# A change to a kernel

A Trainium2 kernel in raw Bass. Each change is traced through the code before it is run; then its result is given, and at the end why.

## The inputs

From the reference program:

~~~python
D_MODEL = 1024
BATCH = 1
SEQ = 512
DEPTH = 2
N_META = 16
N_A_LAYERS = DEPTH // 2
N_B_LAYERS = DEPTH - N_A_LAYERS
NORM_EPS = 1e-6
GDN_QK_HEADS = 8
GDN_V_HEADS = 16
GDN_DK = 128
GDN_DV = 128
GDN_CONV = 4
GDN_CHUNK = 64
GDN_QK_W = GDN_QK_HEADS * GDN_DK
GDN_V_W = GDN_V_HEADS * GDN_DV
GDN_CONV_W = 2 * GDN_QK_W + GDN_V_W
GDN_IN_W = GDN_CONV_W + GDN_V_W + 2 * GDN_V_HEADS
MLA_HEADS = 16
MLA_NOPE = 128
MLA_ROPE = 64
MLA_V = 128
MLA_Q_RANK = 256
MLA_KV_RANK = 128
MLA_QK = MLA_NOPE + MLA_ROPE
MLA_V_W = MLA_HEADS * MLA_V
MLA_IN_W = MLA_Q_RANK + MLA_V_W
ROPE_THETA = 10000.0
Q_BLOCK = 128
DEPTH_2 = 1
CTX_LEN = 256
GRID_W = 64
EPS = 1e-6
MIX_WIDTH = D_MODEL
GLA_WIDTH = MIX_WIDTH // 2
DIFF_WIDTH = MIX_WIDTH - GLA_WIDTH
GLA_HEADS = 4
GLA_DV = GLA_WIDTH // GLA_HEADS
GLA_DK = GLA_DV // 2
GLA_QK = GLA_HEADS * GLA_DK
GLA_GATE_RANK = 16
GLA_GATE_NORM = 16.0
GLA_CHUNK = 64
DIFF_HEADS = 4
DIFF_DV = DIFF_WIDTH // DIFF_HEADS
DIFF_DH = DIFF_DV // 2
def setup_inputs(seed=0):
    out = dict(first_inputs(seed))
    for name, value in second_inputs(seed + 1).items():
        if name != "x":
            out[name + "_2"] = value
    return out
def setup_inputs(seed=0):
    import zlib
    import numpy as np
    out = dict(_drawn_inputs(seed))
    spreads = {}
    factors = {'post_norm': 2.68,
     'gdn_out_norm': 2.867,
     'kv_norm': 4.585,
     'kv_latent_norm': 3.91,
     'mla_q_latent_norm': 8.0,
     'ctx_2': 2.813,
     'b_mod_2': 7.285,
     'norm1_g_2': 8.0,
     'gla_gate_up_2': 3.482,
     'gla_gate_bias_2': 8.0,
     'gla_norm_g_2': 8.0,
     'diff_q_norm_g_2': 8.0,
     'diff_k_norm_g_2': 8.0,
     'diff_lambda_q_2': 64.0,
     'diff_lambda_k_2': 8.0,
     'diff_norm_g_2': 64.0,
     'norm2_g_2': 8.0}
    for name, (base, spread) in spreads.items():
        noise = np.random.default_rng([zlib.crc32(name.encode()), seed]).standard_normal(out[name].shape)
        drawn = base * np.exp(spread * noise) if base else spread * noise
        out[name] = __import__('jax').numpy.asarray(drawn.astype(out[name].dtype))
    for name, factor in factors.items():
        out[name] = (out[name] * factor).astype(out[name].dtype)
    return out
~~~

## The kernel

This version passes the check below. Parts that the changes do not touch are left out, as marked.

~~~python
from contextlib import ExitStack
import concourse.bass as bass
import numpy as np
from concourse import mybir
F32 = mybir.dt.float32
ALU = mybir.AluOpType
ACT = mybir.ActivationFunctionType
AX = mybir.AxisListType
P = 128
D = 1024
KD = D // P
SEQ = 512
# ... lines 13 to 28 left out
CTX = 256
TOK2 = CTX + SEQ
FFN = 2816
KF = FFN // P
# ... lines 33 to 38 left out
    at, out = 0, {}
# ... lines 40 to 46 left out
def _tables():
    c = np.zeros((P, CONST_W), np.float32)
    def put(name, a):
        at, n = CONST[name]
# ... lines 51 to 66 left out
    perm = np.zeros((P, P), np.float32)
# ... lines 68 to 133 left out
class Chain:
    def __init__(self, eng, sem):
        self.eng, self.sem, self.base, self.n = eng, sem, 0, 0
    def link(self, ins):
        ins.then_inc(self.sem, 1)
        self.n += 1
        self.eng.wait_ge(self.sem, self.base + self.n)
# ... lines 141 to 144 left out
def two_blocks(nc, t):
    ctx = ExitStack()
    with ctx:
# ... lines 148 to 154 left out
        big = sb("big", KF * SEQ)
# ... lines 156 to 160 left out
        scr = sb("scr", SCR_N)
        PS = ctx.enter_context(nc.psum_tensor("PS", [P, 8, 512], F32))
        def const(name, rows=P):
            at, n = CONST[name]
            return CT[0:rows, at:at + n]
# ... lines 166 to 176 left out
        def col(name, k=0):
            at = VEC_ROWS[name][0] + k
            return COLS[:, at:at + 1]
# ... lines 180 to 182 left out
        eps = const("eps")[:, 0:1]
        eps128 = const("eps")[:, 1:2]
        one = const("eps")[:, 2:3]
        def halves(bank, rows=P):
            return PS[0:rows, bank:bank + 2, 0:HALF]
        def two(ap):
            return ap.rearrange("p (b n) -> p b n", b=2)
# ... lines 190 to 281 left out
        for k_, x_ in enumerate(SIDE):
# ... lines 283 to 314 left out
        def up(name, n):
            return s[name], n + REUSED.get(name, (None, 0))[1] + (name in CREDITED)
# ... lines 317 to 335 left out
        def gemm_out_pe(pe, n, src, banks, early=None, late=None):
            def rows(m, ks):
# ... lines 338 to 452 left out
        for h_ in range(1, MLA_HEADS):
# ... lines 454 to 498 left out
        def mla_pe(pe):
# ... lines 500 to 571 left out
            def score(n, q):
                j = n % 2
                if q == 0:
                    pe.wait_ge(*up("ex", order_no(n, 2)))
                elif n > 0:
                    pe.wait_ge(*up("ex", order_no(n - 1, 0 if q == 2 else q)))
                x = slice(q * P, (q + 1) * P)
                for a_, b_ in (((0, 272), (272, 528)) if q == 3 else ((0, KEYS[q]),)):
                    mm(scores(q)[:, a_:b_], qn_b[j][:, x], kn_b[j][:, a_:b_], start=True, stop=False)
                    ins = mm(scores(q)[:, a_:b_], qr_b[j][:, x], krr[:, a_:b_], start=False, stop=True)
                ins.then_inc(s["sc"], 1)
            def turn(n, q):
# ... lines 584 to 671 left out
            mm(PS[:, 4, 0:SEQ], const("mean_d"), gacc[:, 0:SEQ], start=True, stop=True).then_inc(s["mo_ms"], 1)
        def mla_act(act):
            A = nc.scalar.activation
            chain = Chain(act, s["act_chain2"])
            link = chain.link
            for k in range(KD):
                act.wait_ge(*up("gres", k + 1))
                A(sqm[:, k, :], hT[:, k, :], ACT.Square).then_inc(s["msq"], 1)
            act.wait_ge(*up("mms", 1))
            link(A(two(mrs), halves(6), ACT.Ln, bias=eps))
            A(mrs, mrs, ACT.Exp, scale=-0.5).then_inc(s["mrstd"], 1)
            act.wait_ge(*up("md_mm", 1))
            A(two(lat0), halves(0), ACT.Copy).then_inc(s["lat"], 1)
            A(two(latsq0), halves(0), ACT.Square).then_inc(s["latsq"], 1)
            for k in range(2):
                act.wait_ge(*up("md_mm", 3 + k))
                A(latq[:, k, :], PS[:, 4 + k, :], ACT.Copy).then_inc(s["lat"], 1)
                A(latsqq[:, k, :], PS[:, 4 + k, :], ACT.Square).then_inc(s["latsq"], 1)
            act.wait_ge(*up("krf", 1))
            A(two(krr), halves(2), ACT.Copy).then_inc(s["krr"], 1)
            act.wait_ge(*up("lms", 1))
            A(two(latr0), halves(0), ACT.Ln, bias=eps).then_inc(s["lrl"], 1)
            A(latrq, PS[:, 4, :], ACT.Ln, bias=eps).then_inc(s["lrl"], 1)
            act.wait_ge(*up("lrl", 1))
            A(latr0, latr0, ACT.Exp, scale=-0.5).then_inc(s["lrs"], 1)
            act.wait_ge(*up("lrl", 2))
            A(latrq, latrq, ACT.Exp, scale=-0.5).then_inc(s["lrs"], 1)
# ... lines 699 to 716 left out
            def soft(n, q):
                k = 4 * (n % 2) + q
                act.wait_ge(*up("mx", order_no(n, q)))
                if n > 0:
                    act.wait_ge(*up("tr", 4 * (n - 1) + (4, 3, 2, 3)[q]))
                A(pr_b[q], scores(q), ACT.Exp, bias=nms[:, k:k + 1], scale=MLA_SCALE, accum_out=psum_[:, k:k + 1])\
                    .then_inc(s["ex"], 1)
# ... lines 724 to 756 left out
            def context(m):
# ... lines 758 to 763 left out
                if m == 5:
                    A(sq2[:, :, 0:CTX], ctxT, ACT.Square).then_inc(s["sq2_d"], 1)
            gemm_out_act(act, "m", yq, lambda ap: ap[:, 0:SEQ], lambda b: PS[:, {0: MOUT[0], 2: MOUT[1], 4: 4}[b], :], context)
        def mla_dve(dve):
            V = nc.vector
            chain = Chain(dve, s["dve_chain2"])
            link = chain.link
# ... lines 771 to 779 left out
            V.tensor_tensor(two(krt), halves(2), two(rope), ALU.mult).then_inc(s["krt"], 1)
# ... lines 781 to 833 left out
        dq = scr[:, 3072:5120].rearrange("p (h n) -> p h n", h=4)
        dk = scr[:, 5120:8192].rearrange("p (h n) -> p h n", h=4)
        dv = scr[:, 8192:11264].rearrange("p (t n) -> p t n", t=6)
        T2 = scr[:, 11264:11264 + TAB2_W - MASK_W]
        acos, asin, starts = T2[:, 0:SEQ], T2[:, SEQ:2 * SEQ], T2[:, 2 * SEQ:2 * SEQ + TOK2]
        masks = CT[:, CONST["incl"][0]:CONST["incl"][0] + MASK_W]
        pmask = masks.rearrange("p (k n) -> p k n", n=32)
        mix = big[:, 0:4096].rearrange("p (k n) -> p k n", k=KD)
# ... lines 842 to 855 stand in the diff
        osq = scr[:, 17664:17664 + SEQ]
        keep = scr[:, 18176:18176 + SEQ]
        dst = scr[:, 19200:19400]
        SQ_MAX = 2.0 ** 64 * (1 - 2.0 ** -24)
        Y = scr[:, 8192:11264].rearrange("p (z k n) -> p z k n", z=2, k=2)
        Yt = big[:, 0:3072].rearrange("p (z k n) -> p z k n", z=2, k=2)
# ... lines 862 to 882 left out
        IN_SLOTS = [(1536, 32, "down"), (256, 256, "gk"), (0, 256, "gq"), (512, 256, "gv"), (768, 256, "gv"),
                    (1568, 256, "dq"), (1824, 256, "dq"), (2080, 256, "dk"), (2336, 256, "dk"), (2592, 256, "dv"),
                    (2848, 256, "dv"), (1024, 256, "gr"), (1280, 256, "gr")]
        IN_TILES = []
        seen = {}
        for n_, (_, w_, kind_) in enumerate(IN_SLOTS):
            for m_ in range(6 if kind_ in ("gv", "dv") else max(w_ // P, 1)):
                IN_TILES.append((n_, kind_, m_, seen.get(kind_, 0)))
                if kind_ not in ("gv", "dv"):
                    seen[kind_] = seen.get(kind_, 0) + 1
            if kind_ in ("gv", "dv"):
                seen[kind_] = seen.get(kind_, 0) + 1
        last_tile = [max(k for k, x in enumerate(IN_TILES) if x[0] == n_) for n_ in range(len(IN_SLOTS))]
# ... lines 896 to 942 stand in the diff
        for x_ in ORDER:
            PAIR_USES += {"lam": lambda x: [("lam", 0, "lam_d", 1)], "glog": lambda x: [("glog", x[1], "glog_e", x[1] + 1)],
                      "diag": lambda x: [("diag", 0, "gmask", 1)],
# ... lines 946 to 953 stand in the diff
                if LV[x_[1]][1] < 5:
                    masked_ += 1
                    PAIR_USES[k_] = x_ + ("gmask", masked_)
                else:
                    copied_ += 1
                    PAIR_USES[k_] = x_ + ("gcopy", copied_)
        PAIR_AT = {x_[0:2]: k_ for k_, x_ in enumerate(PAIR_USES)}
        def pair_bank(what, n):
            return 4 + 2 * (PAIR_AT[what, n] % 2)
# ... lines 963 to 965 left out
        def tile_bank(n):
            return 2 * (n % 2) if n < DV0 else 2 + n % 2
        def b2_sp(sp):
            sp.wait_ge(*up("mout", KD))
            sp.wait_ge(*up("mres", KD))
            def in_slot(n):
                at, w, _ = IN_SLOTS[n]
                sp.dma_start(wslot(n % 4, w), w2v[:, :, at:at + w]).then_inc(s["ii%d" % (n % 4)], 16)
# ... lines 974 to 981 stand in the diff
            sp.dma_start(T2, t["tables2"][:, MASK_W:TAB2_W]).then_inc(s["tab2_in"], 16)
            sp.dma_start(masks, t["tables2"][:, 0:MASK_W]).then_inc(s["tab2_in"], 16)
# ... lines 984 to 988 left out
            for n in range(2):
                sp.dma_start(wslot(n, 256), wo[:, :, 256 * n:256 * n + 256]).then_inc(s["wo_in%d" % n], 16)
            for n in range(2):
                sp.wait_ge(*up("wo_mm", 2 * n + 2))
                sp.dma_start(wslot(n, 256), wo[:, :, 256 * (n + 2):256 * (n + 3)]).then_inc(s["wo_in%d" % n], 16)
# ... lines 994 to 1024 left out
        def b2_pe(pe):
# ... lines 1026 to 1030 left out
            def tile(n, ka, kb):
                sl, kind, m, _ = IN_TILES[n]
                w = wslot(sl % 4, IN_SLOTS[sl][1])
                b = tile_bank(n)
                if ka == 0:
                    pe.wait_ge(*up("ii%d" % (sl % 4), 16 * (sl // 4 + 1)))
                    if n >= 2:
                        pe.wait_ge(*up("te", n - 1))
                    if n in MERGE_NEXT:
                        pe.wait_ge(*up("osr", MERGE_NEXT[n]))
                    if n == 21:
                        pe.wait_ge(*up("snap_d", 10))
                for k in range(ka, kb):
                    if n == 0:
                        pe.wait_ge(*up("xm_d", 2 * k + 2))
                    f = dict(start=(k == 0), stop=(k == KD - 1))
                    if kind in ("gv", "dv"):
                        ins = mm(PS[:, b, 0:256], xm[:, k, m * P:(m + 1) * P], w[:, k, :], **f)
# ... lines 1049 to 1057 stand in the diff
            def pair(what, n):
                last = pair_before(what, n)
                if last:
                    pe.wait_ge(*up(*last))
                return pair_bank(what, n)
            def lam():
                b = pair("lam", 0)
                pe.wait_ge(*up("lam_e", 1))
                mm(PS[:, b, 0:1], const("pm", 2), lame, start=True, stop=True).then_inc(s["lam_mm"], 1)
            def glog(j):
# ... lines 1068 to 1074 stand in the diff
                             down[:, h * TOK2 // 2:(h + 1) * TOK2 // 2], start=True, stop=True)
                ins.then_inc(s["glog"], 1)
            def diag():
                b = pair("diag", 0)
                pe.wait_ge(*up("te", 5))
                for u in range(8):
                    k, c = divmod(u, 4)
                    for r in range(2):
                        rows = slice(64 * r, 64 * r + 64)
# ... lines 1084 to 1088 left out
            def lv_b(n):
# ... lines 1090 to 1094 left out
                blocks = [(a, a) for a in range(4)] if l < 5 else \
                    ([(0, 1), (2, 3)] if z == 0 else [(1, 0), (3, 2)]) if l == 5 else ([(0, 1)] if z == 0 else [(1, 0)])
                for u in range(8):
                    for r in range(2):
                        rows = slice(64 * r, 64 * r + 64)
# ... lines 1100 to 1104 left out
            def ktr(z, part):
# ... lines 1106 to 1111 left out
            def gds(z, n):
# ... lines 1113 to 1115 left out
                if n == 0:
                    pe.wait_ge(*up("te", 17))
# ... lines 1118 to 1124 left out
                ins.then_inc(s["gds"], 1)
            def out(h):
# ... lines 1127 to 1132 left out
                rows = slice(64 * r, 64 * r + 64)
# ... lines 1134 to 1139 left out
            def gms():
                for j in range(2):
                    b = pair("gms", j)
                    pe.wait_ge(*up("gla_sq", 2 * j + 2))
                    for i in range(2):
# ... lines 1145 to 1162 stand in the diff
                    pe.wait_ge(*up("te", 25))
                    pe.wait_ge(*up("drope", 8))
                    pe.wait_ge(*up("dnln", 8))
                for c in range(2):
                    if u >= 1:
                        pe.wait_ge(*up("dex", 2 * (u - 1) + c + 1))
                    r = slice(64 * c, 64 * c + 64)
                    for at, to in ((0, 512), (512, TOK2)):
                        ins = mm(scores128(4 * c)[:, at:to], dq[r, h, q * P:(q + 1) * P], dk[r, h, at:to], start=True,
                                 stop=True)
                    ins.then_inc(s["dsc"], 1)
            def turn(u):
# ... lines 1175 to 1181 left out
            def value(u):
                h = u // 4
                pe.wait_ge(*up("dat", u + 1))
                pe.wait_ge(*up("te", 31 if h < 2 else 37))
# ... lines 1186 to 1189 left out
            def merge_a(h):
                pe.wait_ge(*up("osq", h + 1))
                pe.wait_ge(*up("te", MERGE_TE[h]))
                if h >= 1:
                    pe.wait_ge(*up("osr", h))
                mm(PS[:, MERGE_BANK[h], :], ones, osq, start=True, stop=True).then_inc(s["oss"], 1)
            def rows_out(m, ks):
                sl = m // 2
                for k in ks:
                    ins = mm(PS[:, MBANK[m % 4], :], wslot(sl % 2, 256)[:, k, (m % 2) * P:(m % 2 + 1) * P], mix[:, k, :],
# ... lines 1200 to 1214 stand in the diff
            pe.wait_ge(*up("dmerge", 4))
            for m in range(4):
                rows_out(m, range(4, KD))
            for m in range(4, KD):
                pe.wait_ge(*up("wo_in%d" % (m // 2 % 2), 32))
                pe.wait_ge(*up("x1_d", m - 3))
                rows_out(m, range(KD))
            for k in range(KD):
# ... lines 1223 to 1234 stand in the diff
            with pe.Fori(0, KF // 2) as i:
                ffn(i, 0)
                ffn(i, 1)
# ... lines 1238 to 1245 left out
            def turn(i, j):
# ... lines 1247 to 1258 left out
        def b2_act(act):
            A = nc.scalar.activation
            chain = Chain(act, s["act_chain3"])
            link = chain.link
            for k in range(KD):
                act.wait_ge(*up("mres", k + 1))
                A(sq2[:, k, CTX:TOK2], hx[:, k, :], ACT.Square).then_inc(s["sq2_d"], 1)
# ... lines 1266 to 1268 left out
            A(rs2, rs2, ACT.Exp, scale=-0.5).then_inc(s["rs2_d"], 1)
            for k in range(KD):
                for c in range(2):
                    act.wait_ge(*up("mt_d", 2 * k + c + 1))
                    x = slice(CTX, TOK2) if c == 0 else slice(0, CTX)
                    A(xm[:, k, x], mtmp[:, k, x], ACT.Identity, bias=modb[:, MSH1 + k, c:c + 1]).then_inc(s["xm_d"], 1)
            act.wait_ge(*up("lam_s", 1))
            A(lame, lame, ACT.Exp).then_inc(s["lam_e"], 1)
            def tile(n, ka, kb):
                if kb < KD:
                    return
                sl, kind, m, idx = IN_TILES[n]
# ... lines 1281 to 1288 stand in the diff
                elif kind == "gq":
                    ins = A(gq[:, idx, :], PS[:, b, :], ACT.Copy, scale=0.125)
                elif kind == "gr":
                    if n == GR0:
                        act.wait_ge(*up("gfin", 1))
                    ins = A(gr[:, idx, :], PS[:, b, :], ACT.Copy)
                elif kind == "dq":
# ... lines 1296 to 1303 stand in the diff
                b = pair_bank("glog", j)
                act.wait_ge(*up("glog", j + 1))
                A(two(Y[:, z, k, :]), PS[:, b:b + 2, 0:TOK2 // 2], ACT.Identity, bias=gbias[:, j:j + 1]).then_inc(s["glog_e"], 1)
            def sig_a(z):
                act.wait_ge(*up("gabs", z + 1))
                link(A(Yt[:, z], Yt[:, z], ACT.Exp))
                A(Yt[:, z], Yt[:, z], ACT.Ln, bias=one).then_inc(s["gln"], 1)
            def kd_a(z):
                act.wait_ge(*up("gde", 2 * z + 1))
                A(kdd, kdd, ACT.Exp).then_inc(s["gdx"], 1)
                A(gdec[:, z], cum[:, z, :, (P - 1 if z == 0 else 0)::P], ACT.Exp).then_inc(s["gdx"], 1)
                A(qdec[:, z], cum[:, z, :, CTX:TOK2], ACT.Exp).then_inc(s["gdx"], 1)
            def ktr(z, part):
                b = pair_bank("ktr", 2 * z + part)
                act.wait_ge(*up("gktr", 2 * z + part + 1))
                act.wait_ge(*up(*(("gds", 5) if z == 1 else ("gscan", 4))))
                A(knat2[:, 6 * part:6 * part + 6, :].rearrange("p (b u) n -> p b (u n)", b=2), PS[:, b:b + 2, 0:3 * P],
                  ACT.Copy).then_inc(s["knat2_d"], 1)
            def lv_a(n):
                act.wait_ge(*up("gexp_in", n + 1))
                A(Elv[n % 2], Elv[n % 2], ACT.Exp).then_inc(s["gexp"], 1)
            def lv_c(n):
# ... lines 1326 to 1335 left out
            def out(h):
                b = pair_bank("out", h)
                act.wait_ge(*up("gla_o", h + 1))
                A(oG[:, h, :], PS[:, b, :], ACT.Copy)
                A(gsq2[:, h * SEQ:(h + 1) * SEQ], PS[:, b, :], ACT.Square).then_inc(s["gla_sq"], 1)
            def gms():
                for j in range(2):
                    b = pair_bank("gms", j)
                    act.wait_ge(*up("gla_ms", j + 1))
                    A(gsq2[:, 2 * j * SEQ:2 * (j + 1) * SEQ].rearrange("p (b n) -> p b n", b=2), PS[:, b:b + 2, :], ACT.Ln, bias=eps)\
# ... lines 1346 to 1365 stand in the diff
                        act.wait_ge(*up("gla_o", 4))
                    A(E_b[u % 2][c], scores128(4 * c)[:, 0:TOK2], ACT.Exp, bias=dst[:, 4 * (u % 2) + c:4 * (u % 2) + c + 1],
                      scale=0.125, accum_out=dst[:, 8 + 4 * (u % 2) + c:9 + 4 * (u % 2) + c]).then_inc(s["dex"], 1)
            def turn(u):
# ... lines 1370 to 1372 left out
                A(aT_b[u % 2], scores128(6)[:, 0:TOK2], ACT.Copy).then_inc(s["dat"], 1)
            def value(u):
                h, q = divmod(u, 4)
                act.wait_ge(*up("dpv", u + 1))
                A(mix[:, 4 + h, q * P:(q + 1) * P], PS[:, 7, 256:384], ACT.Copy).then_inc(s["doe"], 1)
            def gated():
                act.wait_ge(*up("te", NT_IN))
                A(gr, gr, ACT.Silu).then_inc(s["gsil"], 1)
            def merge_b(h):
                act.wait_ge(*up("oss_d", h + 1))
# ... lines 1383 to 1389 stand in the diff
            for k in range(KD):
                act.wait_ge(*up("x1_d", k + 1))
                A(sq3[:, k, :], hx[:, k, :], ACT.Square).then_inc(s["sq3_d"], 1)
            act.wait_ge(*up("ms3", 1))
            link(A(rs3, PS[:, 6, :], ACT.Ln, bias=eps))
            A(rs3, rs3, ACT.Exp, scale=-0.5).then_inc(s["rs3_d"], 1)
            for k in range(KD):
                act.wait_ge(*up("mt3_d", k + 1))
                A(xm2[:, k, :], mt3[:, k, :], ACT.Identity, bias=modb[:, MSH2 + k, 0:1]).then_inc(s["xm2_d"], 1)
# ... lines 1399 to 1403 left out
            with act.Fori(0, KD // 2) as i:
                for j in range(2):
                    act.wait_ge(*up("xo_tr", i * 2 + j + 1))
                    act.wait_ge(*up("out_st", i * 32))
                    A(ob[j], PS[:, 4 + j, :], ACT.Copy).then_inc(s["ob_d"], 1)
        def b2_dve(dve):
            V = nc.vector
            chain = Chain(dve, s["dve_chain3"])
            link = chain.link
            TT = V.tensor_tensor
            dve.wait_ge(*up("side_ev", SIDES))
            link(TT(modb, modb, cols("bmod").rearrange("p (t o) -> p t o", o=1).broadcast_to([P, 48, 2]), ALU.add))
            link(V.tensor_scalar(A1, modb[:, MSC1:MSC1 + KD, :], 1.0, None, ALU.add))
            link(V.tensor_scalar(A2, modb[:, MSC2:MSC2 + KD, 0], 1.0, None, ALU.add))
            TT(A1, A1, cols("n1g").rearrange("p (t o) -> p t o", o=1).broadcast_to([P, KD, 2]), ALU.mult)
# ... lines 1419 to 1425 stand in the diff
                    x = slice(CTX, TOK2) if c == 0 else slice(0, CTX)
# ... lines 1427 to 1433 stand in the diff
                dve.wait_ge(*up("lam_mm", 1))
                V.tensor_scalar(nlam, PS[:, pair_bank("lam", 0), 0:1], 0.2, -1.0, ALU.add, ALU.mult).then_inc(s["lam_d"], 1)
            def sig_a(z):
                dve.wait_ge(*up("glog_e", 2 * z + 2))
                link(V.tensor_scalar(Yt[:, z], Y[:, z], -1.0, None, ALU.mult))
                TT(Yt[:, z], Yt[:, z], Y[:, z], ALU.min).then_inc(s["gabs"], 1)
            def sig_b(z):
# ... lines 1441 to 1448 left out
            def kd_a(z):
# ... lines 1450 to 1456 left out
            def kd_b(z):
                dve.wait_ge(*up("gdx", 3 * z + 1))
                TT(kdd, kdd, gk, ALU.mult).then_inc(s["kdd_d"], 1)
                dve.wait_ge(*up("gdx", 3 * z + 3))
                TT(qdec[:, z], qdec[:, z], gq, ALU.mult).then_inc(s["gde"], 1)
# ... lines 1462 to 1466 left out
            def lv_a(n):
# ... lines 1468 to 1475 left out
                TT(E[:, :, :, ki, :], ref, cx[:, :, :, ki, :], ALU.subtract).then_inc(s["gexp_in"], 1)
            def lv_b(n):
# ... lines 1478 to 1480 left out
                TT(E[:, :, :, ki, :], E[:, :, :, ki, :], v(gk[:, :, CTX:TOK2])[:, :, :, ki, :], ALU.mult).then_inc(s["gqk"], 1)
# ... lines 1482 to 1485 left out
            def diag():
                dve.wait_ge(*up("gpair", 1))
                masked(pair_bank("diag", 0), 10, ATc).then_inc(s["gmask"], 1)
            def lv_c(n):
# ... lines 1490 to 1493 left out
                masked(pair_bank("lv", n), 5 * z + l, ATt).then_inc(s["gmask"], 1)
                dve.wait_ge(*up("gmask", 5 * z + l + 2))
                link(TT(ATc, ATc, ATt, ALU.add))
            def blocks():
# ... lines 1498 to 1501 left out
            def gds(z, n):
# ... lines 1503 to 1506 left out
                dve.wait_ge(*up("gds", i + 1))
# ... lines 1508 to 1520 left out
            def gms():
                og_ = oG.rearrange("p k n -> p (k n)")
                dve.wait_ge(*up("gla_r", 1))
                V.scalar_tensor_tensor(out=og_, in0=og_, scalar=col("glan"), in1=gsq2, op0=ALU.mult, op1=ALU.mult)\
                    .then_inc(s["gfin"], 1)
            def gated():
                og_ = oG.rearrange("p k n -> p (k n)")
# ... lines 1528 to 1546 stand in the diff
                    link(V.tensor_reduce(m, scores128(4 * c)[:, 0:TOK2], AX.X, ALU.max))
                    V.tensor_scalar(dst[:, 4 * (u % 2) + c:4 * (u % 2) + c + 1], m, -0.125, None, ALU.mult)\
                        .then_inc(s["dmx"], 1)
            def mixture(u):
                dve.wait_ge(*up("dex", 2 * u + 2))
# ... lines 1552 to 1558 left out
                V.scalar_tensor_tensor(out=E_b[u % 2][0], in0=E_b[u % 2][1], scalar=rr[:, 1:2], in1=E_b[u % 2][0],
                                       op0=ALU.mult, op1=ALU.add).then_inc(s["da"], 1)
            def merge_a(h):
                om = mix[:, 4 + h, :]
                dve.wait_ge(*up("doe", 4 * h + 4))
                if h > 0:
                    dve.wait_ge(*up("dmerge", h))
                link(V.tensor_scalar(osq, om, SQ_MAX, -SQ_MAX, ALU.min, ALU.max))
# ... lines 1567 to 1575 stand in the diff
                link(TT(osq, osq, keep, ALU.mult))
                V.scalar_tensor_tensor(out=om, in0=om, scalar=dng, in1=osq, op0=ALU.mult, op1=ALU.mult)\
# ... lines 1578 to 1585 stand in the diff
                dve.wait_ge(*up("wo_mm", m + 1))
                V.scalar_tensor_tensor(out=hx[:, m, :], in0=PS[:, MBANK[m % 4], :], scalar=modb[:, MG1 + m, 0:1],
                                       in1=hx[:, m, :], op0=ALU.mult, op1=ALU.add).then_inc(s["x1_d"], 1)
# ... lines 1589 to 1607 left out
        def _(sp):
# ... lines 1609 to 1679 left out
        def _(pe):
# ... lines 1681 to 1943 left out
        def _(act):
# ... lines 1945 to 2159 left out
        def _(dve):
# ... lines 2161 to 2423 left out
~~~

## The check

Each version is built for the chip and then run in the instruction-level simulator with its race detector on. The run must end, and the outputs must be finite and agree with the reference within bounds. A version can fail by a data race, a semaphore race, a deadlock, NaN or inf, wrong values, a read of memory that it has not written, or a refusal by the build. The simulator fills memory that was never written with NaN and refuses most reads of bytes that still belong to an earlier tile.

## Change 1, to the kernel above

~~~diff
--- before.py
+++ after.py
@@ -842,14 +842,15 @@
         gr = big[:, 4096:6144].rearrange("p (k n) -> p k n", k=4)
         gq = big[:, 6144:7168].rearrange("p (k n) -> p k n", k=2)
         gk = big[:, 7168:8704].rearrange("p (k n) -> p k n", k=2)
-        down = big[0:32, 8704:9472]
-        gup = big[0:32, 9472:9984].rearrange("p (z n) -> p z n", z=2)
+        down = big[:, 8704:9472]
+        gup = big[:, 9472:9984].rearrange("p (z n) -> p z n", z=2)
         gbias = vecs[:, 2 * P:2 * P + 4]
         lamq, lamk, lamp = big[0:2, 9988:10052], big[0:2, 10052:10116], big[0:2, 10116:10180]
         lame = big[0:2, 10180:10181]
-        q2_b = [scr[:, 9728 + k * TOK2:9728 + (k + 1) * TOK2] for k in range(2)]
-        tiles8 = [(dq[:, k, :], q2_b[k % 2][:, 0:SEQ], SEQ, "dqn") for k in range(4)] + \
-                 [(dk[:, k, :], q2_b[k % 2], TOK2, "dkn") for k in range(4)]
+        q2_b = [big[:, 2048:2048 + TOK2], big[:, 2048 + TOK2:2048 + 2 * TOK2], big[:, 4096:4096 + TOK2],
+                big[:, 4096 + TOK2:4096 + 2 * TOK2]]
+        tiles8 = [(dq[:, k, :], big[:, 2048 + k * SEQ:2048 + (k + 1) * SEQ], SEQ, "dqn") for k in range(4)] + \
+                 [(dk[:, k, :], q2_b[k], TOK2, "dkn") for k in range(4)]
         rtmp = const("ropeq")[:, 0:SEQ]
         E_b = [[scr[:, 13056 + (2 * b + c) * TOK2:13056 + (2 * b + c + 1) * TOK2] for c in range(2)] for b in range(2)]
         aT_b = [scr[:, 16128 + b * TOK2:16128 + (b + 1) * TOK2] for b in range(2)]
@@ -896,47 +897,57 @@
         NT_IN = len(IN_TILES)
         LV = [(z_, l_) for z_ in range(2) for l_ in range(7)]
         DV0, GR0 = 25, 37
-        ORDER = [("tile", 0, 0, KD), ("tile", 1, 0, KD), ("glog", 0), ("glog", 1), ("glog", 2), ("glog", 3),
-                 ("tile", 2, 0, KD), ("lam",), ("sig_a", 0), ("sig_a", 1), ("tile", 3, 0, KD), ("sig_b", 0), ("kd_a", 0),
-                 ("tile", 4, 0, KD), ("sig_b", 1), ("diag",)]
+        ORDER = [("tile", 0, 0, KD), ("tile", 1, 0, 4), ("glog", 0), ("glog", 1), ("sig_a", 0), ("tile", 1, 4, 8), ("glog", 2),
+                 ("glog", 3), ("sig_a", 1), ("tile", 2, 0, KD), ("sig_b", 0), ("tile", 3, 0, KD), ("kd_a", 0),
+                 ("tile", 4, 0, KD), ("lv_a", 0), ("sig_b", 1), ("diag",)]
         for n_ in range(16):
-            if n_ < 14:
+            if 1 <= n_ < 14:
                 ORDER += [("lv_a", n_)]
             if 1 <= n_ < 15:
                 ORDER += [("lv_b", n_ - 1)]
             if n_ < 12:
                 ORDER += [("tile", 5 + n_, 0, KD)]
             else:
-                ORDER += [("tile", 17 + (n_ - 12) // 2, 4 * (n_ % 2), 4 * (n_ % 2) + 4)]
-            ORDER += {0: [("kd_b", 0)], 1: [("ktr", 0, 0), ("ktr", 0, 1)], 3: [("kd_a", 1)], 5: [("kd_b", 1)],
-                      12: [("gds", 0, 0)], 13: [("gds", 0, 1)], 14: [("gds", 0, 2)], 15: [("gds", 0, 3)]}.get(n_, [])
+                ORDER += [("gds", 0, n_ - 12), ("tile", 17 + (n_ - 12) // 2, 4 * (n_ % 2), 4 * (n_ % 2) + 4)]
+            ORDER += {0: [("kd_b", 0)], 1: [("ktr", 0, 0), ("ktr", 0, 1)], 3: [("kd_a", 1)], 5: [("kd_b", 1)]}.get(n_, [])
             if n_ >= 2:
                 ORDER += [("lv_c", n_ - 2)]
-        ORDER += [("tile", 19, 0, 4), ("gds", 0, 4), ("blocks",), ("tile", 19, 4, 8), ("ktr", 1, 0), ("ktr", 1, 1),
-                  ("tile", 20, 0, 4), ("gds", 1, 0), ("gds", 1, 1), ("tile", 20, 4, 8), ("gds", 1, 2), ("gds", 1, 3),
-                  ("gds", 1, 4), ("tile", 21, 0, KD), ("out", 0), ("out", 1), ("out", 2), ("out", 3), ("tile", 22, 0, KD),
-                  ("gms",)]
-        for n_, tile_ in enumerate(((23, 0, 4), (23, 4, 8), (24, 0, 4), (24, 4, 8), (25, 0, 8), (26, 0, 8), (27, 0, 8))):
-            ORDER += [("tile",) + tile_, ("norm_a", n_)] + ([("norm_b", n_ - 1)] if n_ else [])
-        ORDER += [("norm_a", 7), ("norm_b", 6), ("norm_b", 7), ("tile", 28, 0, 8), ("score", 0), ("tile", 29, 0, 8),
-                  ("tile", 30, 0, 8)]
+        ORDER += [("gds", 0, 4), ("sq", 0), ("tile", 19, 0, 4), ("blocks",), ("ktr", 1, 0), ("ktr", 1, 1), ("tile", 19, 4, 8),
+                  ("lam",), ("ms", 0), ("gds", 1, 0), ("tile", 20, 0, 4), ("ln", 0), ("gds", 1, 1), ("gds", 1, 2),
+                  ("tile", 20, 4, 8), ("nx", 0), ("gds", 1, 3), ("gds", 1, 4), ("sq", 1), ("tile", 21, 0, 4), ("perm", 0),
+                  ("out", 0), ("out", 1), ("ms", 1), ("ln", 1), ("tile", 21, 4, 8), ("out", 2), ("out", 3), ("nx", 1),
+                  ("tile", 22, 0, 4), ("perm", 1), ("gms",), ("tile", 22, 4, 8), ("sq", 2), ("tile", 23, 0, 4), ("ms", 2),
+                  ("ln", 2), ("tile", 23, 4, 8), ("nx", 2), ("tile", 24, 0, 4), ("perm", 2), ("tile", 24, 4, 8), ("sq", 3),
+                  ("tile", 25, 0, 8), ("ms", 3), ("ln", 3), ("tile", 26, 0, 8), ("nx", 3), ("tile", 27, 0, 8), ("perm", 3),
+                  ("tile", 28, 0, 8), ("score", 0), ("soft", 0), ("tile", 29, 0, 8), ("tile", 30, 0, 8)]
         halves_ = [("tile", 31 + k_ // 2, 4 * (k_ % 2), 4 * (k_ % 2) + 4) for k_ in range(20)]
-        upto_ = [3 * u_ // 2 for u_ in range(9)] + [14, 15, 16, 18, 19, 20, 20, 20]
+        upto_ = [3 * u_ // 2 for u_ in range(9)] + [14, 15, 16, 17, 18, 19, 20, 20]
         for u_ in range(16):
             h_ = halves_[upto_[u_]:upto_[u_ + 1]]
             if u_ < 15:
                 ORDER += [("score", u_ + 1)]
-            ORDER += h_[:1] + [("mixture", u_), ("turn", u_)] + h_[1:]
+            ORDER += [("mixture", u_), ("turn", u_)]
+            if u_ < 15:
+                ORDER += [("soft", u_ + 1)]
+            if u_ % 4 == 2 and u_ > 4:
+                ORDER += [("merge_c", u_ // 4 - 1)]
+            ORDER += h_[:1] + [("value", u_)] + h_[1:]
             if u_ % 4 == 0 and u_ > 0:
+                ORDER += [("merge_a", u_ // 4 - 1)]
+            if u_ % 4 == 1 and u_ > 4:
                 ORDER += [("merge_b", u_ // 4 - 1)]
-            ORDER += [("value", u_)]
             if u_ == 14:
-                ORDER += [("gated",)]
-            if u_ % 4 == 3 and u_ < 15:
-                ORDER += [("merge_a", u_ // 4)]
-        ORDER += [("mixed",), ("merge_a", 3), ("merge_b", 3)]
-        MERGE_BANK, MERGE_TE, MERGE_NEXT = (3, 2, 3, 2), (34, 37, 40, 41), {35: 1, 38: 2}
+                ORDER += [("merge_c", 2), ("gated",)]
+        ORDER += [("mixed", 0), ("merge_a", 3), ("merge_b", 3), ("merge_c", 3), ("mixed", 1), ("mixed", 2), ("mixed", 3)]
         MBANK = (0, 1, 4, 5)
+        MERGE_BANK, MERGE_TE, MERGE_NEXT, begun_ = [], [], {}, 0
+        for x_ in ORDER:
+            if x_[0] == "tile" and x_[3] == KD:
+                begun_ += 1
+            if x_[0] == "merge_a":
+                MERGE_BANK.append(2 + (begun_ + 1) % 2)
+                MERGE_TE.append(begun_)
+                MERGE_NEXT[begun_ + 1] = x_[1] + 1
         tiles_ = [x for x in ORDER if x[0] == "tile" and x[2] == 0]
         assert [x[1] for x in tiles_] == list(range(NT_IN))
         PAIR_USES = []
@@ -946,8 +957,9 @@
                       "ktr": lambda x: [("ktr", 2 * x[1] + x[2], "knat2_d", 2 * x[1] + x[2] + 1)],
                       "lv_b": lambda x: [("lv", x[1])] + [], "out": lambda x: [("out", x[1], "gla_sq", x[1] + 1)],
                       "gms": lambda x: [("gms", 0, "gla_l", 1), ("gms", 1, "gla_l", 2)],
-                      "norm_a": lambda x: [("ms", x[1], "dnln", x[1] + 1)],
-                      "norm_b": lambda x: [("perm", x[1], "drope", x[1] + 1)]}.get(x_[0], lambda x: [])(x_)
+                      "ms": lambda x: [("ms", x[1], "dnln", 2 * x[1] + 2)] if x[1] < 2 else
+                      [("ms", n_, "dnln", n_ - 1) for n_ in (2 * x[1] - 2, 2 * x[1] - 1)],
+                      "perm": lambda x: [("perm", x[1], "drope", 2 * x[1] + 2)]}.get(x_[0], lambda x: [])(x_)
         masked_, copied_ = 1, 0
         for k_, x_ in enumerate(PAIR_USES):
             if x_[0] == "lv":
@@ -974,8 +986,10 @@
             for n in range(4):
                 in_slot(n)
             sp.wait_ge(*up("gzero", 1))
-            for z in range(2):
-                sp.dma_start(gup[16 * z:16 * z + 16, z, :], t["gla_gate_up_2"][0, z]).then_inc(s["small_in"], 16)
+            for a in range(4):
+                for z in range(2):
+                    at = 32 * a + 16 * z
+                    sp.dma_start(gup[at:at + 16, z, :], t["gla_gate_up_2"][0, z]).then_inc(s["small_in"], 16)
             sp.dma_start(lamq, t["diff_lambda_q_2"][0]).then_inc(s["small_in"], 16)
             sp.dma_start(lamk, t["diff_lambda_k_2"][0]).then_inc(s["small_in"], 16)
             sp.wait_ge(*up("xm_d", 16))
@@ -1049,9 +1063,11 @@
                     elif kind in ("gq", "gr", "dq"):
                         ins = mm(PS[:, b, :], w[:, k, m * P:(m + 1) * P], xm[:, k, CTX:TOK2], **f)
                     else:
-                        rows = 32 if kind == "down" else P
+                        a, rows = (32 * (k % 4), 32) if kind == "down" else (0, P)
+                        if kind == "down":
+                            f = dict(start=(k < 4), stop=(k >= 4))
                         for h in range(2):
-                            ins = mm(PS[0:rows, b + h, 0:TOK2 // 2], w[:, k, m * rows:(m + 1) * rows],
+                            ins = mm(PS[a:a + rows, b + h, 0:TOK2 // 2], w[:, k, m * rows:(m + 1) * rows],
                                      xm[:, k, h * TOK2 // 2:(h + 1) * TOK2 // 2], **f)
                 if kb == KD:
                     ins.then_inc(s["ti"], 1)
@@ -1068,7 +1084,7 @@
                 b = pair("glog", j)
                 z, k = divmod(j, 2)
                 if j == 0:
-                    pe.wait_ge(*up("small_in", 64))
+                    pe.wait_ge(*up("small_in", 160))
                     pe.wait_ge(*up("te", 1))
                 for h in range(2):
                     ins = mm(PS[:, b + h, 0:TOK2 // 2], gup[:, z, k * P:(k + 1) * P],
@@ -1145,18 +1161,25 @@
                         h = 2 * j + i
                         ins = mm(PS[:, b + i, :], const("mean_128"), gsq2[:, h * SEQ:(h + 1) * SEQ], start=True, stop=True)
                     ins.then_inc(s["gla_ms"], 1)
-            def norm_a(n):
-                b = pair("ms", n)
-                _, q2, w, _ = tiles8[n]
-                pe.wait_ge(*up("dnsq", n + 1))
-                for h in range(2):
-                    ins = mm(PS[:, b + h, 0:w // 2], const("mean_64"), q2[:, h * w // 2:(h + 1) * w // 2], start=True, stop=True)
-                ins.then_inc(s["dnms"], 1)
-            def norm_b(n):
-                b = pair("perm", n)
-                x, _, w, _ = tiles8[n]
-                pe.wait_ge(*up("dnx", n + 1))
-                mm(PS[:, b, :], const("perm"), x[:, w - SEQ:w], start=True, stop=True).then_inc(s["dperm"], 1)
+            def ms(j):
+                for n in (2 * j, 2 * j + 1):
+                    _, q2, w, _ = tiles8[n]
+                    pe.wait_ge(*up("dnsq", n + 1))
+                    if j < 2:
+                        b = (pair("ms", j) if n == 2 * j else pair_bank("ms", j)) + n % 2
+                        ins = mm(PS[:, b, :], const("mean_64"), q2, start=True, stop=True)
+                    else:
+                        b = pair("ms", n - 2)
+                        for h in range(2):
+                            ins = mm(PS[:, b + h, 0:w // 2], const("mean_64"), q2[:, h * w // 2:(h + 1) * w // 2], start=True,
+                                     stop=True)
+                    ins.then_inc(s["dnms"], 1)
+            def perm(j):
+                b = pair("perm", j)
+                for n in (2 * j, 2 * j + 1):
+                    x, _, w, _ = tiles8[n]
+                    pe.wait_ge(*up("dnx", n + 1))
+                    mm(PS[:, b + n % 2, :], const("perm"), x[:, w - SEQ:w], start=True, stop=True).then_inc(s["dperm"], 1)
             def score(u):
                 h, q = divmod(u, 4)
                 if u == 0:
@@ -1200,15 +1223,15 @@
                              start=(k == 0), stop=(k == KD - 1))
                 if ks[-1] == KD - 1:
                     ins.then_inc(s["wo_mm"], 1)
-            def mixed():
-                pe.wait_ge(*up("mix_d", 1))
-                pe.wait_ge(*up("dex", 32))
-                for m in range(4):
-                    pe.wait_ge(*up("wo_in%d" % (m // 2), 16))
-                    rows_out(m, range(4))
+            def mixed(m):
+                if m == 0:
+                    pe.wait_ge(*up("mix_d", 1))
+                    pe.wait_ge(*up("dex", 32))
+                pe.wait_ge(*up("wo_in%d" % (m // 2), 16))
+                rows_out(m, range(4))
             skip = lambda *a: None
             part = {"tile": tile, "lam": lam, "glog": glog, "diag": diag, "lv_b": lv_b, "ktr": ktr, "gds": gds, "out": out,
-                    "gms": gms, "norm_a": norm_a, "norm_b": norm_b, "score": score, "turn": turn, "value": value,
+                    "gms": gms, "ms": ms, "perm": perm, "score": score, "turn": turn, "value": value,
                     "merge_a": merge_a, "mixed": mixed}
             for x in ORDER:
                 part.get(x[0], skip)(*x[1:])
@@ -1223,12 +1246,13 @@
                 pe.wait_ge(*up("sq3_d", k + 1))
                 ins = mm(PS[:, 6, :], const("mean_d"), sq3[:, k, :], start=(k == 0), stop=(k == KD - 1))
             ins.then_inc(s["ms3"], 1)
-            pe.wait_ge(*up("xm2_d", KD))
             def ffn(i, j):
                 pe.wait_ge(*up("fi%d" % j, i * 32 + 32))
                 pe.wait_ge(*up("hid_d", i * 2))
                 for g in range(2):
                     for k in range(KD):
+                        if j == 0 and g == 0:
+                            pe.wait_ge(*up("xm2_d", k + 1))
                         ins = mm(PS[:, 2 * j + g, :], wslot(2 + j, 256)[:, k, g * P:(g + 1) * P], xm2[:, k, :],
                                  start=(k == 0), stop=(k == KD - 1))
                     ins.then_inc(s["fi_mm"], 1)
@@ -1281,8 +1305,8 @@
                 act.wait_ge(*up("ti", n + 1))
                 b = tile_bank(n)
                 if kind == "dv":
-                    if n == 28:
-                        act.wait_ge(*up("dnx", 8))
+                    if n == DV0:
+                        act.wait_ge(*up("gds", 10))
                     ins = A(dv[:, m, idx * 256:(idx + 1) * 256], PS[:, b, 0:256], ACT.Copy)
                 elif kind == "gv":
                     ins = A(gv[:, m, idx * 256:(idx + 1) * 256], PS[:, b, 0:256], ACT.Copy)
@@ -1296,8 +1320,7 @@
                     ins = A(dq[:, idx, :], PS[:, b, :], ACT.Copy)
                 else:
                     o = down if kind == "down" else (gk if kind == "gk" else dk)[:, idx, :]
-                    rows = 32 if kind == "down" else P
-                    ins = A(two(o), PS[0:rows, b:b + 2, 0:TOK2 // 2], ACT.Copy)
+                    ins = A(two(o), PS[:, b:b + 2, 0:TOK2 // 2], ACT.Copy)
                 ins.then_inc(s["te"], 1)
             def glog(j):
                 z, k = divmod(j, 2)
@@ -1346,20 +1369,30 @@
                         .then_inc(s["gla_l"], 1)
                 act.wait_ge(*up("gla_l", 2))
                 A(gsq2, gsq2, ACT.Exp, scale=-0.5).then_inc(s["gla_r"], 1)
-            def norm_a(n):
-                x, q2, w, _ = tiles8[n]
-                b = pair_bank("ms", n)
-                if n == 0:
-                    act.wait_ge(*up("gds", 10))
-                if n >= 2:
-                    act.wait_ge(*up("dnx", n - 1))
-                act.wait_ge(*up("te", 18 + n))
-                A(q2, x, ACT.Square).then_inc(s["dnsq"], 1)
-                act.wait_ge(*up("dnms", n + 1))
-                A(two(q2), PS[:, b:b + 2, 0:w // 2], ACT.Ln, bias=eps).then_inc(s["dnln"], 1)
-                act.wait_ge(*up("dnln", n + 1))
-                A(q2, q2, ACT.Exp, scale=-0.5).then_inc(s["dnr"], 1)
-            def score(u):
+            def sq(j):
+                if j == 2:
+                    act.wait_ge(*up("dnx", 4))
+                if j == 3:
+                    act.wait_ge(*up("gfin", 1))
+                for n in (2 * j, 2 * j + 1):
+                    x, q2, _, _ = tiles8[n]
+                    act.wait_ge(*up("te", 18 + n))
+                    A(q2, x, ACT.Square).then_inc(s["dnsq"], 1)
+            def ln(j):
+                for n in (2 * j, 2 * j + 1):
+                    _, q2, w, _ = tiles8[n]
+                    act.wait_ge(*up("dnms", n + 1))
+                    if j < 2:
+                        ins = A(q2, PS[:, pair_bank("ms", j) + n % 2, :], ACT.Ln, bias=eps)
+                    else:
+                        b = pair_bank("ms", n - 2)
+                        ins = A(two(q2), PS[:, b:b + 2, 0:w // 2], ACT.Ln, bias=eps)
+                    ins.then_inc(s["dnln"], 1)
+                for n in (2 * j, 2 * j + 1):
+                    _, q2, _, _ = tiles8[n]
+                    act.wait_ge(*up("dnln", n + 1))
+                    A(q2, q2, ACT.Exp, scale=-0.5).then_inc(s["dnr"], 1)
+            def soft(u):
                 for c in range(2):
                     act.wait_ge(*up("dmx", 2 * u + c + 1))
                     if u < 2:
@@ -1383,7 +1416,7 @@
                 A(osq, PS[:, MERGE_BANK[h], :], ACT.Sqrt, bias=const("eps")[:, 3:4], scale=2.0 ** -9).then_inc(s["osr"], 1)
             skip = lambda *a: None
             part = {"tile": tile, "glog": glog, "sig_a": sig_a, "kd_a": kd_a, "ktr": ktr, "lv_a": lv_a, "lv_c": lv_c,
-                    "out": out, "gms": gms, "norm_a": norm_a, "score": score, "turn": turn, "value": value, "gated": gated,
+                    "out": out, "gms": gms, "sq": sq, "ln": ln, "soft": soft, "turn": turn, "value": value, "gated": gated,
                     "merge_b": merge_b}
             for x in ORDER:
                 part.get(x[0], skip)(*x[1:])
@@ -1419,7 +1452,7 @@
             TT(A2, A2, cols("n2g"), ALU.mult)
             link(V.tensor_scalar(dng, col("diffn"), 0.8 * 2.0 ** -6, None, ALU.mult))
             dve.wait_ge(*up("mres", KD))
-            V.memset(big[0:32, 9472:9984], 0.0).then_inc(s["gzero"], 1)
+            V.memset(big[:, 9472:9984], 0.0).then_inc(s["gzero"], 1)
             dve.wait_ge(*up("rs2_d", 1))
             for k in range(KD):
                 for c in range(2):
@@ -1427,7 +1460,7 @@
                     src = hx[:, k, :] if c == 0 else ctxT[:, k, :]
                     V.scalar_tensor_tensor(out=mtmp[:, k, x], in0=src, scalar=A1[:, k, c:c + 1], in1=rs2[:, x],
                                            op0=ALU.mult, op1=ALU.mult).then_inc(s["mt_d"], 1)
-            dve.wait_ge(*up("small_in", 64))
+            dve.wait_ge(*up("small_in", 160))
             link(TT(lamp, lamq, lamk, ALU.mult))
             V.tensor_reduce(lame, lamp, AX.X, ALU.add).then_inc(s["lam_s"], 1)
             def lam():
@@ -1528,19 +1561,23 @@
                 dve.wait_ge(*up("gsil", 1))
                 dve.wait_ge(*up("gfin", 1))
                 TT(og_, og_, gr.rearrange("p k n -> p (k n)"), ALU.mult).then_inc(s["mix_d"], 1)
-            def norm_b(n):
-                x, q2, w, g = tiles8[n]
-                dve.wait_ge(*up("dnr", n + 1))
-                V.scalar_tensor_tensor(out=x, in0=x, scalar=col(g), in1=q2, op0=ALU.mult, op1=ALU.mult)\
-                    .then_inc(s["dnx"], 1)
-                xs = x[:, w - SEQ:w]
-                dve.wait_ge(*up("dperm", n + 1))
-                if n > 0:
-                    dve.wait_ge(*up("drope", n))
-                TT(rtmp, PS[:, pair_bank("perm", n), :], asin, ALU.mult)
-                link(TT(xs, xs, acos, ALU.mult))
-                TT(xs, xs, rtmp, ALU.add).then_inc(s["drope"], 1)
-            def score(u):
+            def nx(j):
+                for n in (2 * j, 2 * j + 1):
+                    x, q2, _, g = tiles8[n]
+                    dve.wait_ge(*up("dnr", n + 1))
+                    V.scalar_tensor_tensor(out=x, in0=x, scalar=col(g), in1=q2, op0=ALU.mult, op1=ALU.mult)\
+                        .then_inc(s["dnx"], 1)
+            def perm(j):
+                for n in (2 * j, 2 * j + 1):
+                    x, _, w, _ = tiles8[n]
+                    xs = x[:, w - SEQ:w]
+                    dve.wait_ge(*up("dperm", n + 1))
+                    if n > 0:
+                        dve.wait_ge(*up("drope", n))
+                    TT(rtmp, PS[:, pair_bank("perm", j) + n % 2, :], asin, ALU.mult)
+                    link(TT(xs, xs, acos, ALU.mult))
+                    TT(xs, xs, rtmp, ALU.add).then_inc(s["drope"], 1)
+            def soft(u):
                 for c in range(2):
                     dve.wait_ge(*up("dsc", 2 * u + c + 1))
                     m = dst[:, 16 + c:17 + c]
@@ -1567,9 +1604,10 @@
                 V.scalar_tensor_tensor(out=osq, in0=osq, scalar=2.0 ** -10, in1=osq, op0=ALU.mult, op1=ALU.mult)\
                     .then_inc(s["osq"], 1)
             def merge_b(h):
-                om = mix[:, 4 + h, :]
                 dve.wait_ge(*up("oss", h + 1))
                 V.tensor_scalar(keep, PS[:, MERGE_BANK[h], :], 2.0 ** 118 * (1 - 2.0 ** -20), None, ALU.is_lt).then_inc(s["oss_d"], 1)
+            def merge_c(h):
+                om = mix[:, 4 + h, :]
                 dve.wait_ge(*up("osr", h + 1))
                 dve.wait_ge(*up("oss_d", h + 1))
                 link(V.reciprocal(osq, osq))
@@ -1578,8 +1616,8 @@
                     .then_inc(s["dmerge"], 1)
             skip = lambda *a: None
             part = {"lam": lam, "sig_a": sig_a, "sig_b": sig_b, "kd_a": kd_a, "kd_b": kd_b, "lv_a": lv_a, "lv_b": lv_b,
-                    "diag": diag, "lv_c": lv_c, "blocks": blocks, "gds": gds, "gms": gms, "gated": gated, "norm_b": norm_b,
-                    "score": score, "mixture": mixture, "merge_a": merge_a, "merge_b": merge_b}
+                    "diag": diag, "lv_c": lv_c, "blocks": blocks, "gds": gds, "gms": gms, "gated": gated, "nx": nx, "perm": perm,
+                    "soft": soft, "mixture": mixture, "merge_a": merge_a, "merge_b": merge_b, "merge_c": merge_c}
             for x in ORDER:
                 part.get(x[0], skip)(*x[1:])
             for m in range(KD):
~~~

### Trace

1. Hunks in order.
- 842: `down` and `gup` widen to 128 partitions. Norm scratch (`tiles8`, `q2_b`) moves from `scr` to `big` 2048:5632.
- 896: `ORDER` is rebuilt: `norm_a`/`norm_b` become `sq`, `ms`, `ln`, `nx`, `perm`; `soft` splits from `score`; `merge_c` splits from `merge_b`. `MERGE_*` are computed.
- 946: `PAIR_USES` entries for `ms` and `perm`.
- 974, 1068, 1427: eight `gup` DMAs; `small_in` 64 becomes 160.
- 1049, 1296: `down` uses four 32-partition groups.
- 1145, 1200, 1223: PE `ms`, `perm`, `mixed(m)`, per-k `xm2_d`.
- 1281, 1346, 1383: ACT `dv` wait, `sq`, `ln`, `soft`.
- 1419, 1528, 1567, 1578: wider memset; DVE `nx`, `perm`, `soft`, `merge_c`.

2. `down`. For k=0, a=0, start; k=3, a=96, start; k=4, a=0, stop; k=7, a=96, stop. Each quadrant holds k plus k+4. Does one start clear another group? The Trainium skill's PSUM page makes a zero region one bank by the quadrants written, so the four groups are separate. `glog` then contracts 128 rows of `down` with `gup` repeated four times, which sums the four partials. Rows not loaded are zeroed by `V.memset(big[:, 9472:9984], 0.0)` behind `gzero`. DMA count: 8 + 2 = 10, times 16 = 160. Both waits match.

3. `ms` banks. For j<2 the pair holds two full 512-column banks, and `dnln` 2j+2 is the release: right. For j=2 the release is `n_ - 1` with `n_` = 2, 3, giving `dnln` 1, 2, whereas tiles 4 and 5 finish at `dnln` 5, 6. Does a later use of the bank go early? The pair sequence is ms2, ms3, perm2, ms4, ms5, perm3. perm2 takes ms2's bank, but its matmul waits `dnx` 5, which needs `dnr` 5, which needs `dnln` 5. ms4 takes ms3's bank, and PE has by then waited `dnx` 6, hence `dnln` 6. perm3 takes ms4's bank behind `dnx` 7. The score waits `dnln` 8 and `drope` 8. The constants are too small, yet other waits cover them.

4. Norm scratch. dq tiles use 2048:4096; `sq(2)` reuses 2048:3584 after `dnx` 4; `sq(3)` uses 4096:5632 after `gfin` 1. Can `gr` be written there early? Its first tile is 37, after score 0 on PE, which waits `drope` 8, hence `dnx` 8. Closed. `sq(0)` also lies on `Yt[:, 1]` (1536:3072); the places of `cum`, `kdd`, `knat2` and `Elv` are in left-out lines, so nothing is concluded there. `te` waits: `sq(0)` needs 19, and tile 18 precedes it; `sq(3)` needs 25, and tile 24 precedes it. The `dv` write now waits `gds` 10 at tile 25, standing in for the old wait in `norm_a(0)`.

5. Does splitting `soft` deadlock? Per u the order is score(u+1), mixture(u), turn(u), soft(u+1), value(u). PE's score(u+1) waits `dex` of unit u, raised by ACT's soft(u) in the trip before. DVE's soft(u+1) needs only `dsc`, already issued. `E_b[(u+1)%2]` is rewritten after ACT's turn(u-1) follows PE's transposes. No cycle.

6. Merge banks. After u=4, 7 halves are done: tiles 31 to 33, so `begun_` = 34, bank 2+35%2 = 3, next 35. Tile 35's first half is at u=5 in `h_[1:]`, after value(5), and it waits `osr` 1 from ACT's `merge_b(0)`. ACT skips a half tile (`if kb < KD: return`), so it reaches `merge_b(0)`. After u=8: 12 halves, 37, next 38, reached at u=10. After u=12: 17 halves, 39, next 40, reached at u=14. No cycle.

7. `merge_c` entries. `if u_ % 4 == 2 and u_ > 4` fires at u=6 (h=0), u=10 (h=1) and u=14 (14//4 - 1 = 2). Then `if u_ == 14: ORDER += [("merge_c", 2), ("gated",)]` adds h=2 again. After the loop comes `("merge_c", 3)`. Is one of these suppressed? The DVE loop `for x in ORDER: part.get(x[0], skip)(*x[1:])` runs every entry, so `merge_c(2)` runs twice.

8. First consequence, on DVE. Call one ends with the `scalar_tensor_tensor` that reads `osq`, writes `om` and increments `dmerge` to 3, unlinked. Between the calls DVE has only skipped entries (tile, value). Call two waits `osr` 3 and `oss_d` 3, both already met, then issues `link(V.reciprocal(osq, osq))`. Nothing waits for `dmerge` 3, so `osq` is rewritten with its reader not known to be finished. `merge_a` has `dve.wait_ge(*up("dmerge", h))` for exactly that reuse. The VectorE page says its drain is not a data-visibility fence. Call two's final instruction also updates `om` again, scaling head 2 by `dng` once more and by the inverted factor: wrong values too.

9. Second consequence, across engines. `dmerge` counts 1, 2, 3, 4 after h=0, 1, 2, 2, and 5 after h=3. PE's `pe.wait_ge(*up("dmerge", 4))` was meant for h=3 but is met by the repeated h=2. PE then reads `mix[:, 7, :]` in `rows_out(m, range(4, KD))`. Does another PE wait order the read after `merge_c(3)`? `merge_a(3)` on PE waits `osq` 4, earlier than ACT's `osr` 4 and DVE's `merge_c(3)`. `mixed(1..3)` wait `wo_in` only. `wo_in` is a weight load. So the write of `mix[:, 7]` and its read on PE are unordered.

10. Remaining places. In `ffn`, `xm2_d` k+1 is awaited at j=0, g=0, before every first read; later reads follow on PE. `lam` moves late; `lame` is ready from `lam_e`, and `nlam` is written before the first mixture in DVE order, so that mixture's wait for `lam_d` 1 is met and orders the read. Both close.

11. Ranking. The repeated `merge_c(2)` is certain on every schedule. Met first is the unordered reuse of `osq` on DVE; if that were tolerated, the `mix[:, 7]` read on PE has no edge from its writer. The wrong factor on head 2 would only show at the output comparison, after the race detector has had both accesses. All increments of `dmerge` come from one engine in order, so it is no semaphore race. The forecast is a data race.

Verdict before the run: it fails with a data race (chance of passing: 4 in 100).

### Result

The version produced NaN or inf.

~~~text
NonfiniteError: scr has 65536 nonfinite elements, 100%
~~~

## Trying a fix

Step 7 found the repeated `merge_c(2)`. The message's 65536 elements of `scr` equal 128 × 512, the size of `osq`. Likely `keep` zeroed `osq` in the first call, so the repeated `reciprocal` gave inf throughout. Only the extra u=14 entry must go; `gated` stays.

~~~diff
--- before.py
+++ after.py
@@ -938,5 +938,5 @@
                 ORDER += [("merge_b", u_ // 4 - 1)]
             if u_ == 14:
-                ORDER += [("merge_c", 2), ("gated",)]
+                ORDER += [("gated",)]
         ORDER += [("mixed", 0), ("merge_a", 3), ("merge_b", 3), ("merge_c", 3), ("mixed", 1), ("mixed", 2), ("mixed", 3)]
         MBANK = (0, 1, 4, 5)
~~~

Each head now gets one `merge_c`, at u=6, 10, 14 and after the loop, so no reciprocal is taken of an already merged `osq`. `dmerge` ends at 4 with head 3, which is what PE waits for before `rows_out`. `merge_b(2)` at u=13 precedes the kept entry, so no wait cycle appears. The remaining risk is a fault that the early stop hid in the tail or in left-out lines; that weighs little. Chance of passing: 90 in 100.

The patched version passed the check.

The run confirms that one `merge_c` per head passes the whole check; it was not run on a chip. It does not show that `keep` was zero everywhere. The patch cures the fault and gives up nothing: `merge_c(2)` stays at u=14, before `value(14)`. The forecast's "what PE waits for before `rows_out`" holds for the calls that read `mix` from k=4 on; `mixed` calls `rows_out(m, range(4))` before that wait.

## Why change 1 failed

The rule comes from the code: `merge_c` inverts `osq` in place, so it is valid once per refill by ACT's `merge_b`. The second call's waits, `osr` 3 and `oss_d` 3, were already met and could not hold it back. Before the change, the inversion was part of DVE's `merge_b`, which `ORDER` listed once per head.

A chip would be harmed: any schedule scales head 2 a second time, by `dng` and the inverted factor; where `keep` is zero, the second reciprocal gives inf, and inf times that zero gives NaN for `om`. The extra `dmerge` count also lets PE pass `dmerge` 4 before head 3 is merged.

The trace in hindsight. Step 7 found the duplicated entry, and step 11 ranked its effects wrongly. Step 8 noted an "inverted factor: wrong values too" but never put the mask's zero through it: `keep` is 0 or 1, `TT(osq, osq, keep, ALU.mult)` can leave 0, and the next `V.reciprocal(osq, osq)` then gives inf. That write comes before the PE read of step 9.

Step 8's race is unproven. The VectorE page measures a stale read after a write; reusing `osq` after its reader is the other direction, and the message reports no race there. Step 9's early `dmerge` 4 is a real second effect, but later; the run reported the nonfinite values instead. The patched version has neither, since its `merge_c` runs once per head.

Step 6 miscounted `upto_`. After u=8 there are 14 halves, `begun_` 38 and next 39; after u=12 there are 18, 40 and 41. Tile 41 does not exist, and 39 begins at u=11 after `merge_b(1)`, so its conclusion holds.

To carry over. When a rebuilt schedule list issues an in-place stage twice, compute the second call on the first call's output, masked zeros through a reciprocal included, before ranking the ordering faults that the extra increment causes.
